# A change to a kernel

A Trainium2 kernel in Tile. Each change is traced through the code before it is run; then its result is given, and at the end why.

## The inputs

From the reference program:

~~~python
D_MODEL = 1024
BATCH = 1
SEQ = 1024
DEPTH = 2
N_MIXERS = 2
N_A_LAYERS = (DEPTH + 1) // 2
N_B_LAYERS = DEPTH // 2
CHUNK = 128
GATE_WIDTH = D_MODEL
GATE_GROUPS = 8
GATE_GROUP_DIM = GATE_WIDTH // GATE_GROUPS
WINDOW_DILATIONS = ((128, 1), (512, 4), (2048, 16))
N_DIL_GROUPS = len(WINDOW_DILATIONS)
ATT_HEADS = 8
HEAD_DIM = 64
ATT_WIDTH = ATT_HEADS * HEAD_DIM
N_BUCKETS = 32
MAX_EXACT = N_BUCKETS // 2
REL_MAX_DISTANCE = max(w for w, _ in WINDOW_DILATIONS)
D_FF = 4 * D_MODEL
EPS = 1e-6
NEG_INF = -1e30
kernel_name = "interleaved_gmlp_dilated_attention_trunk"
_drawn_inputs = setup_inputs
def setup_inputs(seed: int = 0) -> dict:
    key = jax.random.key(seed)
    ks = jax.random.split(key, 16)
    f32 = jnp.float32
    nrm = lambda k, shape, s: jax.random.normal(k, shape, f32) * s
    qkv_cols = 3 * N_DIL_GROUPS * ATT_HEADS * HEAD_DIM
    return {
        "x": jax.random.normal(ks[0], (BATCH, SEQ, D_MODEL), f32),
        "mix_norm_g": 1.0 + nrm(ks[1], (DEPTH, D_MODEL), 0.05),
        "mlp_norm_g": 1.0 + nrm(ks[2], (DEPTH, D_MODEL), 0.05),
        "final_norm_g": 1.0 + nrm(ks[3], (D_MODEL,), 0.05),
        "a_w_in": nrm(ks[4], (N_A_LAYERS, D_MODEL, 2 * GATE_WIDTH), D_MODEL ** -0.5),
        "a_ln_g": 1.0 + nrm(ks[5], (N_A_LAYERS, GATE_WIDTH), 0.05),
        "a_ln_b": nrm(ks[6], (N_A_LAYERS, GATE_WIDTH), 0.02),
        "a_w_s": nrm(ks[7], (N_A_LAYERS, GATE_GROUPS, CHUNK, CHUNK), CHUNK ** -0.5),
        "a_b_s": 1.0 + nrm(ks[8], (N_A_LAYERS, GATE_GROUPS, CHUNK), 0.1),
        "a_w_out": nrm(ks[9], (N_A_LAYERS, GATE_WIDTH, D_MODEL), GATE_WIDTH ** -0.5),
        "b_w_qkv": nrm(ks[10], (N_B_LAYERS, D_MODEL, qkv_cols), D_MODEL ** -0.5),
        "b_w_out": nrm(ks[11], (N_B_LAYERS, ATT_WIDTH, D_MODEL), ATT_WIDTH ** -0.5),
        "rel_bias": nrm(ks[12], (N_BUCKETS, N_DIL_GROUPS * ATT_HEADS), 0.5),
        "w_up": nrm(ks[13], (DEPTH, D_MODEL, D_FF), D_MODEL ** -0.5),
        "w_down": nrm(ks[14], (DEPTH, D_FF, D_MODEL), D_FF ** -0.5),
    }
def setup_inputs(seed=0):
    import zlib
    import numpy as np
    out = dict(_drawn_inputs(seed))
    spreads = {}
    factors = {'a_ln_g': 2.7, 'a_ln_b': 6.621}
    for name, (base, spread) in spreads.items():
        noise = np.random.default_rng([zlib.crc32(name.encode()), seed]).standard_normal(out[name].shape)
        drawn = base * np.exp(spread * noise) if base else spread * noise
        out[name] = __import__('jax').numpy.asarray(drawn.astype(out[name].dtype))
    for name, factor in factors.items():
        out[name] = (out[name] * factor).astype(out[name].dtype)
    return out
~~~

## The kernel

This version passes the check below. Parts that the changes do not touch are left out, as marked.

~~~python
from contextlib import ExitStack, nullcontext
import numpy as np
import concourse.bass as bass
import concourse.tile as tile
from concourse import mybir
from concourse._compat import with_exitstack
from concourse.masks import make_identity
F32 = mybir.dt.float32
F32R = mybir.dt.float32r
AF = mybir.ActivationFunctionType
ALU = mybir.AluOpType
PSUM = bass.MemoryType.PSUM
DRAM = bass.MemoryType.DRAM
P = 128
D = 1024
S = 1024
HALF = 512
KT = D // P
EPS = 1e-6
NEG = 1e30
BIG = 3.0e38
DIL = (1, 4, 16)
VEC = 384
def half(s):
    return slice(s * HALF, (s + 1) * HALF)
def blk(b, n=1):
    return slice(b * P, (b + n) * P)
class Event:
    def __init__(self):
        self.t = None
class Flow:
    def __init__(self):
        self.t, self.side = 0.0, []
    def add(self, gen, after=0.0):
        self.side.append([gen, (None, self.t + after)])
    def pe(self, ns):
        self.t += ns
    def ready(self, s):
        ev, at = s[1]
# ... lines 40 to 48 left out
    def pump(self):
        while True:
            for s in self.side:
                at = self.ready(s)
                if at is not None and at <= self.t:
                    self.step(s)
                    break
            else:
                return
    def run(self, ns):
        self.t += ns
        self.pump()
    def until(self, there):
        while not there():
            at = [a for a in (self.ready(s) for s in self.side) if a is not None]
            self.t = max(self.t, min(at))
            self.pump()
    def drain(self):
        while self.side:
            at = [a for a in (self.ready(s) for s in self.side) if a is not None]
            self.t = max(self.t, min(at))
            self.pump()
ORDER = (1, 2, 0)
COL = 0.422
TRANSPOSE = 115.0
PRIO = 60
WARM = 11
# ... lines 76 to 90 stand in the diff
    ctx.enter_context(tc.manual_schedule(engines={mybir.EngineType.PE}))
    def temp():
        return tpool.tile([P, HALF], F32, tag="t", name="t")
    def spare():
        return tpool.tile([P, HALF], F32, tag="b", name="b", bufs=2)
    def rtemp():
        return tpool.tile([P, HALF], F32R, tag="t", name="tr")
    def slot(shape=(P, S), dtype=F32, name="s"):
# ... lines 99 to 108 stand in the diff
    def pair(name="y"):
        return Pair(slot((P, 2, HALF), F32R, name))
    def wpair(name="wp"):
        return Pair(wpool.tile([P, 2, HALF], F32R, tag="w", name=name))
    def raw():
        return tpool.tile([P, HALF], F32, tag="r", name="r", bufs=4)
    def load(src, t=None):
        src, n = src if isinstance(src, list) else [src], 0
        t = raw() if t is None else t
        for x in src:
            nc.sync.dma_start(t[:, n:n + x.shape[1]], x)
            n += x.shape[1]
        return t[:, 0:n]
    def mm_bank():
        return psm.tile([P, HALF], F32, tag="mm", name="mm")
    def at_bank():
        return psa.tile([P, HALF], F32, tag="at", name="at")
# ... lines 126 to 131 left out
    def transpose(out, src):
        nc.tensor.transpose(out, src, ident)
        flow.pe(TRANSPOSE)
    vec = const.tile([P, 7, KT], F32, name="vec")
    nc.scalar.dma_start(vec, vecs)
    ident = const.tile([P, P], F32, name="ident")
    make_identity(nc, ident)
    ones = const.tile([P, P], F32, name="ones")
    nc.vector.memset(ones, 1.0)
    scalars = small.tile([P, 2], F32, name="scalars", bufs=1)
# ... lines 142 to 154 stand in the diff
        for i in range(2):
            split(hi[:, half(i)], lo[:, half(i)], load(src[:, half(i)]))
        return hi, lo
    def mm(bank, w, cols, x, ks=None):
        hi, lo = w
        n = len(cols)
        for k in range(n) if ks is None else ks:
            c = cols[k]
            flow.until(lambda: len(x) > k)
            matmul(bank, hi[:, c], x[k][0], start=(k == 0), stop=False)
            matmul(bank, hi[:, c], x[k][1], start=False, stop=False)
            matmul(bank, lo[:, c], x[k][0], start=False, stop=(k == n - 1))
            flow.pump()
    KCOLS = [blk(k) for k in range(KT)]
    roots = []
    def rsqrt(src, scale, out=None):
        n = src.shape[1]
        sd = small.tile([P, n], F32, tag="sd", name="sd")
        roots.append(nc.scalar.activation(sd, src, AF.Sqrt, bias=eps, scale=scale).ins)
        v = small.tile([P, n], F32, tag="rv", name="rv")
        nc.vector.tensor_scalar(v, src, scale, EPS, op0=ALU.mult, op1=ALU.add)
# ... lines 176 to 183 left out
    class Square:
        def __init__(self, cols):
            self.cols, self.acc = cols, None
            self.n = cols.stop - cols.start
        def add(self, k):
            sq = temp()[:, 0:self.n]
            nc.scalar.activation(sq, h[k][:, self.cols], AF.Square)
            if k == 0:
                self.acc = sq
                self.parts = [sq]
            elif k < KT - 1:
                nc.gpsimd.tensor_tensor(self.acc, self.acc, sq, op=ALU.add)
            elif self.n < HALF:
                self.parts.append(sq)
            else:
                nc.vector.tensor_tensor(self.acc, self.acc, sq, op=ALU.add)
        def rms(self, out=None):
            ps = at_bank()
# ... lines 202 to 213 left out
    def normed(sq, gi, out):
# ... lines 215 to 217 left out
        for k in range(KT):
            t = temp()
            nc.vector.scalar_tensor_tensor(t, h[k][:, sq.cols], vec[:, gi, k:k + 1], pb, op0=ALU.mult, op1=ALU.mult)
            hi, lo = pair().both()
# ... lines 222 to 228 left out
    def add_h(o, cols, ps):
        x = h[o][:, cols]
        nc.vector.tensor_tensor(x, x, ps, op=ALU.add)
    def both(w, cols, ys, out):
        for s in range(2):
            b = mm_bank()
            mm(b, w, cols, ys[s])
            out(s, b)
    SEVEN = (1, 5, 7, 6, 2, 3, 4)
    def three(bank, w, c, x, start, stop, own=slice(0, HALF), **kw):
# ... lines 239 to 247 stand in the diff
            self.own, self.place = own or raw, place or wpair
            self.w = {}
# ... lines 250 to 257 stand in the diff
            r3 = temp()[:, 0:r[0, 0].shape[1]]
            tt(r3, r[0, 0], r[1, 0], op=ALU.subtract)
            tt(r[1, 0], r[1, 0], r[1, 1], op=ALU.add)
            tt(r[1, 1], r[1, 0], r[0, 0], op=ALU.subtract)
            yield
            self.split(1, r[0, 0])
            tt(r[0, 0], r[0, 1], r[1, 1], op=ALU.subtract)
            yield
            for p, src in ((5, r[1, 0]), (7, r3), (6, r[1, 1]), (2, r[0, 1]), (3, r[0, 0])):
                self.split(p, src)
                yield
    def ahead(w):
        it = w.steps() if w else iter(())
        return lambda: next(it, None)
    def plain(layer, q):
        w = {}
        for j in range(2):
            for i in range(2):
                w[i, j] = wpair().split(load(w_up[layer, q, i, j]))
        return w
    class Terms:
        def __init__(self):
            self.blocks = {(j, s): [] for j in range(2) for s in range(2)}
            self.t = {1: self.blocks[0, 0], 2: self.blocks[1, 0], 3: self.blocks[1, 1], 4: [], 5: [], 6: [], 7: []}
            self.kept = []
        def first(self, sq, gi):
# ... lines 284 to 294 left out
        def second(self, sq, gi):
# ... lines 296 to 298 left out
            tt = nc.vector.tensor_tensor
# ... lines 300 to 322 left out
        def last(self):
# ... lines 324 to 326 left out
    def start_terms(sq, s, gi, terms):
        flow.add((terms.second if s else terms.first)(sq, gi), LAT["sum"])
    vg = {}
    wsh = slot((P, 8, P), F32R, "wsh")
    wsl = slot((P, 8, P), F32R, "wsl")
    rb = slot((P, 8, P), F32, "rb")
    rsb = slot(name="rsb")
    rs = const.tile([P, 8], F32, name="rs")
    ys = [[], []]
    sq = [Square(half(0)), Square(half(1))]
    def load_x(s, k):
# ... lines 338 to 351 stand in the diff
        yield 0
    gate_raw = []
    def gate_loads():
        for i in range(2):
            w3 = spare().rearrange("p (g t) -> p g t", g=4)
            nc.scalar.dma_start(w3, w_s[:, 4 * i:4 * i + 4, :])
            gate_raw.append(w3)
        nc.scalar.dma_start(rb.rearrange("p m t -> p (m t)"), b_s.partition_broadcast(P))
    def gate_weights():
# ... lines 361 to 367 left out
        for i in range(2):
            ps = at_bank()
            for e, w in enumerate((wsh, wsl)):
                matmul(ps, one, w[:, 4 * i:4 * i + 4, :], start=e == 0, stop=e == 1)
            for g in range(4):
                m = 4 * i + g
                nc.vector.scalar_tensor_tensor(rb[:, m, :], ps[:, blk(g)], vec[:, 6, m:m + 1], rb[:, m, :],
                                               op0=ALU.mult, op1=ALU.add)
            yield 1000
    v_done = [Event() for _ in range(8)]
    gated = [Event() for _ in range(8)]
    def spatial():
# ... lines 380 to 385 stand in the diff
            mv = small.tile([P, 2], F32, tag="mv", name="mv")
            nc.vector.bn_aggr(mv, st.rearrange("p a b -> p (a b)"))
# ... lines 388 to 398 stand in the diff
                ps = at_bank()
                for g in range(4):
                    o, m = ps[:, blk(g)], 4 * i + g
                    matmul(o, hi[:, blk(g)], wsh[:, m, :], start=True, stop=False)
                    matmul(o, hi[:, blk(g)], wsl[:, m, :], start=False, stop=False)
                    matmul(o, lo[:, blk(g)], wsh[:, m, :], start=False, stop=True)
                for g in range(4):
                    m = 4 * i + g
                    nc.vector.scalar_tensor_tensor(v[:, blk(m)], ps[:, blk(g)], vec[:, 5, m:m + 1], rb[:, m, :],
# ... lines 408 to 414 stand in the diff
                if (n, f) in banks:
                    if n not in vg:
                        vg[n] = slot(name="vg")
                    gelus.append(nc.scalar.activation(vg[n][:, half(f)], banks.pop((n, f)), AF.Gelu,
                                                      scale=rs[:, n:n + 1]).ins)
            v_done[n].t = v_done[n].t or flow.t
    for gi, chunks in enumerate(((0, 1, 2), (3, 4, 5), (6, 7))):
        banks = {}
        for k in range(KT):
            if gi == 0:
                load_x(0, k)
                if k >= 5:
# ... lines 427 to 434 stand in the diff
                if k == 7:
                    flow.add(gate_weights())
                    for i in range(3):
                        scaled(1, i)
            if gi == 1:
                if k == 0:
                    flow.add(spatial())
                if k < 5:
                    load_x(1, k + 3)
                    scaled(1, k + 3)
            if k == 0:
                for i, n in enumerate(chunks):
                    for f in range(2):
                        banks[n, f] = mm_bank() if 2 * i + f >= 6 - MMB else at_bank()
            order = [(e, i, n, f) for i, n in enumerate(chunks) for f in range(2) for e in range(3)]
# ... lines 450 to 456 stand in the diff
                    flow.pump()
                if k == 7 and e == 2 and f == 1:
                    if i == 0 and gi < 2:
                        sq[gi].rms(rs[:, 4 * gi:4 * gi + 4])
# ... lines 461 to 506 stand in the diff
            hidden[k, what] = dram.tile([P, HALF], F32, tag=f"hid{k}_{what}", name=f"hid{k}_{what}", bufs=1)
        return hidden[k, what]
    def kept(k, terms):
        for what, t in terms.items():
            nc.sync.dma_start(hidden_tile(k, what), t)
    def squared(t, src=None):
        nc.scalar.activation(t, t if src is None else src, AF.Relu)
        nc.scalar.activation(t, t, AF.Square)
    def hidden_terms(q, c11, c21, c12, c22, t2, store=True):
        t3 = spare()
        nc.vector.tensor_tensor(t3, c22, c12, op=ALU.subtract)
        nc.vector.tensor_tensor(c12, c12, c11, op=ALU.subtract)
        if store:
            kept(q, {1: c11, 3: c22, 7: t3, 5: c12})
        nc.vector.tensor_tensor(t2, c22, c12, op=ALU.subtract)
        t4 = spare()
        nc.vector.tensor_tensor(t4, c21, t2, op=ALU.subtract)
# ... lines 524 to 529 stand in the diff
        tiles = [(q, i) for q in range(2) for i in range(2)]
        c = {}
        def held_terms(q):
            hidden_terms(q, c[q, 0, 0], c[q, 1, 0], c[q, 0, 1], c[q, 1, 1], c[q, 0, 0])
        for s in range(2):
            banks = [at_bank() if (n < 2) == (s == 1) else mm_bank() for n in range(4)]
            if s == 0:
                banks = [mm_bank() if n < 3 else at_bank() for n in range(4)]
            order = [(j, k) for j in range(2) for k in range(4)] if s == 0 else [(j, k) for k in range(4) for j in range(2)]
            for n, (j, k) in enumerate(order):
                xs = x.blocks[j, s]
# ... lines 541 to 544 left out
            for b, (q, i) in zip(banks, tiles):
                c[q, i, s] = temp()
                with tc.high_priority(offset=PRIO):
                    squared(c[q, i, s], b)
                if s and i and q == 0:
                    held_terms(q)
            if s == 0:
                w = up_weights(2)
                for _ in w.steps():
# ... lines 554 to 560 stand in the diff
            a = mm_bank()
            product(a, w[1], x.t[1])
            if q > 2:
                more()
            u = temp()
            evacuated = nc.scalar.activation(u, a, AF.Copy).ins
            if q == 2:
                with tc.issue_after(evacuated):
# ... lines 569 to 575 left out
            c22 = temp()
            evacuated = nc.scalar.activation(c22, d, AF.Copy).ins
# ... lines 578 to 594 left out
            emptied = nc.vector.tensor_tensor(c22, c22, e, op=ALU.add).ins
# ... lines 596 to 607 left out
            c11 = temp()
# ... lines 609 to 611 left out
            c12 = temp()
# ... lines 613 to 616 left out
            c21 = temp()
            nc.vector.tensor_tensor(c21, u, e, op=ALU.add)
            squared(c21)
            if q < 14:
                hidden_terms(q, c11, c21, c12, c22, u)
            elif q == 14:
                held = hidden_terms(q, c11, c21, c12, c22, u, False)
            else:
                kept(q, {(0, 0): c11, (1, 0): c21, (0, 1): c12, (1, 1): c22})
# ... lines 626 to 732 stand in the diff
    bvec = dram.tile([8, 3, VEC], F32, name="bvec", bufs=1)
    def bias_rows():
        for g in range(3):
            oh = temp()
            nc.scalar.dma_start(oh[0:33, 0:VEC], onehot[:, g, :])
            yield 12000
            ps = at_bank()
            matmul(ps[0:8, 0:VEC], tab[:, 8 * g:8 * g + 8], oh[0:33, 0:VEC], passes=4, start=True, stop=True)
# ... lines 741 to 743 left out
    def value_weights(r, place=None):
# ... lines 745 to 751 left out
    mlp(0, terms, first, [(half(s), begin_attention) for s in range(2)])
    ys = nxt
# ... lines 754 to 767 left out
        src = rev[:, 0:2 * w]
# ... lines 769 to 777 left out
    def own(t, g):
        return t if g == 0 else t.rearrange("p (q r) -> p q r", r=DIL[g])
# ... lines 780 to 783 left out
    U = []
# ... lines 785 to 826 left out
        src = vd[i // 4][:, i % 4]
# ... lines 828 to 839 left out
    def place(g, kb):
        return (kb % 2, kb // 2) if g == 1 else (kb // 4, kb % 4)
# ... lines 842 to 851 left out
        hi, lo = u.V[part][:, :, 0:4:3, :], u.V[part][:, :, 1:3, :]
        with tc.high_priority(offset=PRIO):
# ... lines 854 to 856 left out
        first = u.left == 1
        yield LAT["v"]
        (u.v_first if first else u.v).t = flow.t
# ... lines 860 to 862 left out
        u.V, u.left = None, 2
        u.bias = bias_tile(u.hp, g)
        load = lambda m: weight(w_qkv[3 * (u.hp * 3 + g) + m])
# ... lines 866 to 913 left out
        at = [0, keys[0][1] * P]
        return keys, at, at[1] + keys[1][1] * P
    def scores(u, j):
        keys, at, width = geometry(u.g, j)
# ... lines 918 to 926 left out
        ps = []
# ... lines 928 to 939 left out
    def turned(u, j, ps, last=False):
        _, _, width = geometry(u.g, j)
# ... lines 942 to 952 left out
        keys, at, _ = geometry(u.g, j)
        parts = {}
# ... lines 955 to 1014 left out
        u, n0, pts, at = U[-1], len(seq) - 4, {}, {0: ts}
        def pair(x):
            yield (u.v if x else u.v_first), 0
            if x == 0:
                u.N = slot(name="N")
            for j in (2 * x, 2 * x + 1):
                values(u, j, pts[j])
            valued[u.hp, x].t = flow.t
        yield 600
        at[1] = begin(n0 + 1)
# ... lines 1025 to 1051 left out
        quick = tc.high_priority(offset=PRIO)
# ... lines 1053 to 1061 left out
        d2 = small.tile([P, 4, 2], F32, tag="d2", name="d2", bufs=2)
# ... lines 1063 to 1099 left out
        with tc.high_priority(offset=PRIO):
# ... lines 1101 to 1111 left out
        hi, lo = pair("o").both()
# ... lines 1113 to 1139 left out
    sq = [Square(half(0)), Square(half(1))]
    terms = Terms()
# ... lines 1142 to 1190 left out
def _onehot():
    e = np.zeros((33, 3, VEC), np.float32)
    rel = np.arange(VEC) - (P - 1)
# ... lines 1194 to 1198 left out
def _stationary(w):
    k, m = w.shape
    return np.ascontiguousarray(w.reshape(k // P, P, m // P, P).transpose(2, 1, 0, 3).reshape(m // P, P, k))
def kernel(**inputs):
    import concourse.bacc as bacc
    from concourse.bass_utils import run_bass_kernel_spmd
    a = {n: np.asarray(v) for n, v in inputs.items()}
    col = lambda v: np.asarray(v).reshape(KT, P).T
    w_in = a["a_w_in"][0]
    qkv = a["b_w_qkv"][0].reshape(D, 3, 3, 4, P).transpose(0, 3, 2, 1, 4).reshape(D, 36 * P)
# ... lines 1209 to 1219 stand in the diff
        "w_vt": vt,
        "w_bo": a["b_w_out"][0].reshape(4, P, D),
        "rel": a["rel_bias"],
        "w_up": up,
        "w_dn": dn[..., 0:15, :].reshape(2, 4, 2, 2, P, 15 * P),
        "w_dl": dn[..., 15, :].transpose(0, 1, 4, 2, 3, 5).reshape(2, 4, P, HALF),
        "vecs": np.stack([col(a["mix_norm_g"][0]), col(a["mlp_norm_g"][0]), col(a["mix_norm_g"][1]),
                          col(a["mlp_norm_g"][1]), col(a["final_norm_g"]), col(a["a_ln_g"][0]),
# ... lines 1228 to 1234 stand in the diff
        maps[f"in_{name}"] = v
        args.append(nc.dram_tensor(f"in_{name}", v.shape, mybir.dt.from_np(v.dtype), kind="ExternalInput").ap())
    args.append(nc.dram_tensor("outT", (D, S), F32, kind="ExternalOutput").ap())
    with tile.TileContext(nc) as tc:
        trunk(tc, *args)
    r = run_bass_kernel_spmd(nc, [maps], core_ids=[0])
    return np.ascontiguousarray(r.results[0]["outT"].T).reshape(1, S, D)
~~~

## The check

Each version is built for the chip and then run in the instruction-level simulator with its race detector on. The run must end, and the outputs must be finite and agree with the reference within bounds. A version can fail by a data race, a semaphore race, a deadlock, NaN or inf, wrong values, a read of memory that it has not written, or a refusal by the build. The simulator fills memory that was never written with NaN and refuses most reads of bytes that still belong to an earlier tile. Tile gives a tile its slot at its first write; tiles of one tag take their slots in the order in which the code first writes them, while other ready work may be reordered; a deadlock over slots is found when the kernel is built.

## Change 1, to the kernel above

~~~diff
--- before.py
+++ after.py
@@ -76,15 +76,15 @@
 MMB = 3
 LAT = dict(sum=2600.0, rms=2600.0, tile=1600.0, gate=8500.0, soft=4200.0, turn=3800.0, fe=1300.0, v=2000.0, qk=2700.0, merge=2600.0, out=700.0, fex=3.0, ve=1600.0, vd=6000.0)
 @with_exitstack
-def trunk(ctx: ExitStack, tc: tile.TileContext, xT, w_u, w_v, w_o, w_s, b_s, w_qkv, w_vt, w_bo, rel,
+def trunk(ctx: ExitStack, tc: tile.TileContext, xT, w_u, w_v, w_on, w_ol, w_s, b_s, w_qkv, w_vt, w_bo, rel,
           w_up, w_dn, w_dl, vecs, onehot, outT):
     nc = tc.nc
     flow = Flow()
     const = ctx.enter_context(tc.tile_pool(name="const", bufs=1))
-    slots = ctx.enter_context(tc.tile_pool(name="slots", bufs=28))
+    slots = ctx.enter_context(tc.tile_pool(name="slots", bufs=40))
     wpool = ctx.enter_context(tc.tile_pool(name="wpool", bufs=8))
     tpool = ctx.enter_context(tc.tile_pool(name="tpool", bufs=8))
-    small = ctx.enter_context(tc.tile_pool(name="small", bufs=4))
+    small = ctx.enter_context(tc.tile_pool(name="small", bufs=3))
     psm = ctx.enter_context(tc.tile_pool(name="psm", bufs=MMB, space=PSUM))
     psa = ctx.enter_context(tc.tile_pool(name="psa", bufs=8 - MMB, space=PSUM))
     dram = ctx.enter_context(tc.tile_pool(name="dram", bufs=2, space=DRAM))
@@ -99,10 +99,10 @@
         return slots.tile(list(shape), dtype, tag="s", name=name)
     class Pair:
         def __init__(self, t):
-            self.hi, self.lo = t[:, 0, :], t[:, 1, :]
-        def split(self, src):
+            self.hi, self.lo = t if isinstance(t, tuple) else (t[:, 0, :], t[:, 1, :])
+        def split(self, src, engine=None):
             n = src.shape[1]
-            split(self.hi[:, 0:n], self.lo[:, 0:n], src)
+            split(self.hi[:, 0:n], self.lo[:, 0:n], src, engine)
             return self
         def both(self):
             return self.hi, self.lo
@@ -142,13 +142,13 @@
     eps, warm = scalars[:, 0:1], scalars[:, 1:2]
     nc.vector.memset(eps, EPS)
     nc.scalar.activation(warm, eps, AF.Copy)
-    h = [const.tile([P, S], F32, name=f"h{k}") for k in range(KT)]
+    h = [slot(name="h") for k in range(KT)]
     idle = psa.tile([P, HALF], F32, tag="at", name="idle")
     for _ in range(WARM):
         nc.tensor.matmul(idle[:, 0:P], ones, ones, start=True, stop=True)
-    def split(hi, lo, src):
+    def split(hi, lo, src, engine=None):
         nc.scalar.activation(hi, src, AF.Copy)
-        nc.vector.tensor_tensor(lo, src, hi.bitcast(F32), op=ALU.subtract)
+        (engine or nc.vector).tensor_tensor(lo, src, hi.bitcast(F32), op=ALU.subtract)
     def weight(src):
         lo = wpool.tile([P, D], F32R, tag="w", name="wlo")
         hi = wpool.tile([P, D], F32R, tag="w", name="whi")
@@ -239,9 +239,10 @@
         matmul(bank, w.hi[:, c], x.hi[:, own], start=start, stop=False, **kw)
         matmul(bank, w.hi[:, c], x.lo[:, own], start=False, stop=False, **kw)
         matmul(bank, w.lo[:, c], x.hi[:, own], start=False, stop=stop, **kw)
-    def product(bank, w, xs, more=False):
-        for k, x in enumerate(xs):
-            three(bank, w, blk(k), x, not more and k == 0, k == len(xs) - 1, skip_group_check=True)
+    def product(bank, w, xs, more=False, n=None):
+        for k in range(n or len(xs)):
+            flow.until(lambda: len(xs) > k)
+            three(bank, w, blk(k), xs[k], not more and k == 0, k == (n or len(xs)) - 1, skip_group_check=True)
             flow.pump()
     class Weights:
         def __init__(self, src, own=None, place=None):
@@ -250,8 +251,19 @@
             self.r = {ij: load(src(*ij), self.own()) for ij in ((1, 0), (1, 1), (0, 0), (0, 1))}
         def __getitem__(self, p):
             return self.w[p]
-        def split(self, p, src):
-            self.w[p] = self.place().split(src)
+        def split(self, p, src, engine=None):
+            self.w[p] = self.place().split(src, engine)
+        def combine(self):
+            r, tt = self.r, nc.gpsimd.tensor_tensor
+            s2, s4, r3 = spare(), spare(), self.own()
+            tt(r3, r[0, 0], r[1, 0], op=ALU.subtract)
+            tt(r[1, 0], r[1, 0], r[1, 1], op=ALU.add)
+            tt(s2, r[1, 0], r[0, 0], op=ALU.subtract)
+            tt(s4, r[0, 1], s2, op=ALU.subtract)
+            self.src = {1: r[0, 0], 3: s4, 2: r[0, 1], 5: r[1, 0], 7: r3, 6: s2, 4: r[1, 1]}
+        def parts(self, ps):
+            for p in ps:
+                self.split(p, self.src[p], None if p in (1, 3, 2) else nc.gpsimd)
         def steps(self):
             r, tt = self.r, nc.gpsimd.tensor_tensor
             self.split(4, r[1, 1])
@@ -338,14 +350,35 @@
         nc.sync.dma_start(h[k][:, half(s)], xT[k * P:(k + 1) * P, half(s)])
     def scaled(s, k):
         x, g = h[k][:, half(s)], vec[:, 0, k:k + 1]
-        hi, lo = pair().both()
+        y = pair()
+        hi, lo = y.both()
         if (s, k) == (0, 0):
             nc.vector.tensor_scalar(hi, x, g, None, op0=ALU.mult)
         else:
             nc.scalar.activation(hi, x, AF.Copy, scale=g)
         nc.vector.scalar_tensor_tensor(lo, x, g, hi.bitcast(F32), op0=ALU.mult, op1=ALU.subtract)
-        ys[s].append((hi, lo))
+        ys[s].append(y)
         sq[s].add(k)
+    def x_combine(k):
+        for o in (k, k + 4):
+            nc.scalar.activation(h[o], h[o], AF.Copy, scale=vec[:, 0, o:o + 1])
+        y = [h[o][:, half(s)] for o in (k, k + 4) for s in range(2)]
+        tt = nc.gpsimd.tensor_tensor
+        tt(y[0], y[1], y[0], op=ALU.subtract)
+        tt(y[1], y[3], y[1], op=ALU.subtract)
+        tt(y[3], y[3], y[0], op=ALU.subtract)
+        tt(y[2], y[2], y[3], op=ALU.subtract)
+    def x_terms():
+        for p, k in [(5, k) for k in range(4)] + [(7, k) for k in range(4)] + [(p, k) for k in range(4) for p in (6, 4)]:
+            if (p, k) == (6, 1):
+                yield v_done[7], 0
+            y = h[k if p in (5, 7) else k + 4][:, half(p in (7, 6))]
+            if (p, k) == (4, 3):
+                t = temp()
+                nc.gpsimd.tensor_copy(t, y)
+                y = t
+            xs[p].append(pair("x").split(y, nc.gpsimd if p in (7, 4) else None))
+            yield XT
     def spread_rms(s):
         pb = spread(rs[:, 4 * s:4 * s + 4])
         nc.scalar.activation(rsb[:, half(s)], pb, AF.Copy)
@@ -380,6 +413,8 @@
         for n in range(8):
             yield v_done[n], 600
             v = vg[n]
+            quick = tc.high_priority(offset=PRIO // 2) if n > 0 else nullcontext()
+            quick.__enter__()
             st = small.tile([P, 2, 6], F32, tag="bn", name="bn")
             for i in range(2):
                 nc.vector.bn_stats(st[:, i, :], v[:, i * HALF:(i + 1) * HALF])
@@ -388,11 +423,13 @@
             r = rsqrt(mv[:, 1:2], 1.0)
             parts = []
             for i in range(2):
-                t, hi, lo = temp(), rtemp(), rtemp()
+                hi, lo = rtemp(), rtemp()
                 c = slice(i * HALF, (i + 1) * HALF)
-                nc.vector.tensor_scalar(t, v[:, c], mv[:, 0:1], r, op0=ALU.subtract, op1=ALU.mult)
+                t = v[:, c]
+                nc.vector.tensor_scalar(t, t, mv[:, 0:1], r, op0=ALU.subtract, op1=ALU.mult)
                 split(hi, lo, t)
                 parts.append((hi, lo))
+            quick.__exit__(None, None, None)
             yield LAT["gate"]
             for i in range(2):
                 hi, lo = parts[i]
@@ -408,7 +445,8 @@
                                                    op0=ALU.mult, op1=ALU.add)
                 yield 500
             gated[n].t = flow.t
-    gelus = []
+    gelus, last_w = [], []
+    XT = 400.0
     def v_out(banks, chunks):
         for n in chunks:
             for f in range(2):
@@ -427,8 +465,13 @@
                     load_x(1, k - 5)
             if gi == 0:
                 scaled(0, k)
-            with tc.issue_after(roots[0] if k == 1 else gelus[5]) if gi == 1 and k else nullcontext():
-                w = weight(w_v[k])
+            if gi < 2:
+                with tc.issue_after(roots[0] if k == 1 else gelus[5]) if gi == 1 and k else nullcontext():
+                    w = weight(w_v[k])
+            else:
+                for i in range(3) if k == 0 else range(k + 2, min(k + 3, KT)):
+                    last_w.append(weight(w_v[i]))
+                w = last_w[k]
             if gi == 0:
                 if k == 5:
                     gate_loads()
@@ -450,7 +493,7 @@
             if gi == 0 and k == 0:
                 order.sort(key=lambda t: (t[0], t[3]))
             for e, i, n, f in order:
-                x, c = ys[n // 4][k], blk(n % 4)
+                x, c = ys[n // 4][k].both(), blk(n % 4)
                 matmul(banks[n, f], x[e == 1][:, c], w[e == 2][:, half(f)], start=(k == 0 and e == 0),
                        stop=(k == 7 and e == 2))
                 if e == 2:
@@ -461,46 +504,24 @@
                         flow.add(spread_rms(gi), 4000)
                     else:
                         v_out(banks, chunks[:i + 1])
-    def u_out(m, s, ps):
-        t = temp()
-        nc.vector.tensor_tensor(t, ps, rsb[:, half(s)], op=ALU.mult)
+            if gi == 2 and k == 0:
+                xs = {1: ys[0][0:4], 2: ys[0][4:8], 3: ys[1][4:8], 4: [], 5: [], 6: [], 7: []}
+            if gi == 1 and k > 3:
+                with tc.issue_after(gelus[5]):
+                    x_combine(k - 4)
+            if gi == 2 and k == 0:
+                first_u = Weights(lambda i, j: w_u[0, i, j], temp)
+                first_u.combine()
+            if gi == 2 and k == 3:
+                flow.add(x_terms())
+    def u_out(q, i, s, src, t=None):
+        m, t = q + 4 * i, temp() if t is None else t
+        flow.until(lambda: gated[4 * s + 3].t is not None)
+        (nc.vector if q == 3 or (i, s) == (0, 0) else nc.gpsimd).tensor_tensor(t, src, rsb[:, half(s)], op=ALU.mult)
         nc.scalar.activation(t, t, AF.Gelu)
         for b in range(4):
-            x = vg[4 * s + b][:, blk(m)]
-            nc.vector.tensor_tensor(x, x, t[:, blk(b)], op=ALU.mult)
-    def u_split(s):
-        out = []
-        for m in range(8):
-            hi, lo = pair().both()
-            for b in range(4):
-                split(hi[:, blk(b)], lo[:, blk(b)], vg[4 * s + b][:, blk(m)])
-            out.append((hi, lo))
-        return out
-    us = []
-    for tiles in ((0, 1, 2), (3,), (4,), (5, 6, 7)):
-        w = [weight(w_u[m]) for m in tiles]
-        for s in range(2):
-            for i, m in enumerate(tiles):
-                b = mm_bank()
-                mm(b, w[i], KCOLS, ys[s])
-                flow.until(lambda: gated[4 * s + 3].t is not None)
-                u_out(m, s, b)
-            if tiles[-1] == 7:
-                us.append(u_split(s))
-    sq = [Square(half(0)), Square(half(1))]
-    terms = Terms()
-    for tiles in ((0, 1), (2,), (3,), (4, 5, 6, 7)):
-        w = [weight(w_o[m]) for m in tiles]
-        for s in range(2):
-            for i, m in enumerate(tiles):
-                b = mm_bank()
-                mm(b, w[i], KCOLS, us[s])
-                add_h(m, half(s), b)
-                sq[s].add(m)
-            if tiles[-1] == 7:
-                start_terms(sq[s], s, 1, terms)
-                if s == 0:
-                    first = [plain(0, q) for q in range(2)]
+            nc.vector.tensor_tensor(t[:, blk(b)], t[:, blk(b)], vg[4 * s + b][:, blk(m)], op=ALU.mult)
+        return t
     hidden = {}
     def hidden_tile(k, what):
         if (k, what) not in hidden:
@@ -524,6 +545,115 @@
         if store:
             kept(q, {2: c21, 6: t2, 4: t4})
         return {1: c11, 3: c22, 7: t3, 5: c12, 2: c21, 6: t2, 4: t4}
+    class Down:
+        def __init__(self, w, wl, n):
+            self.w, self.wl, self.n = w, wl, n
+            self.order = [n - 1, *range(n - 1)]
+            self.x = {k: {} for k in self.order}
+            self.u, self.xe = {}, {}
+            self.todo = [(t % 4, range(max(0, t - 3), min(t, n - 1) + 1)) for t in range(n + 3)]
+            self.fetch = {t: k for t, k in enumerate(self.order) if t > 1}
+            if n < 4:
+                self.todo = [(0, range(2)), (1, range(3)), (2, range(3)), (3, range(3)), (0, range(2, 3))]
+                self.fetch = {1: 1}
+            self.end = len(self.todo) - 1
+            self.final = {a: t for t, (a, _) in enumerate(self.todo)}
+        def weights(self, t, **kw):
+            a, ks = self.todo[t]
+            runs = []
+            for k in (self.order[i] for i in ks):
+                if runs and k == runs[-1][1]:
+                    runs[-1][1] += 1
+                else:
+                    runs.append([k, k + 1])
+            return Weights(lambda i, j: [self.w[a, i, j][:, lo * P:hi * P] for lo, hi in runs], **kw)
+        def take(self, k, src, which, engine=None):
+            for p in which:
+                self.x[k][p] = pair("hx").split(src[p], engine)
+        def early(self, which):
+            src = {}
+            for n, p in enumerate(which):
+                if n % 2 == 0:
+                    two = slot((P, 2, HALF), F32, "hr")
+                src[p] = load(hidden_tile(0, p), two[:, n % 2, :])
+            self.take(0, src, which, None)
+        def inputs(self, t, which):
+            if t in self.fetch:
+                k = self.fetch[t]
+                self.take(k, {p: load(hidden_tile(k, p), temp()) for p in which}, which)
+        def run(self, w, side=iter(())):
+            for t, (a, ks) in enumerate(self.todo):
+                hs = {(i, s): h[a + 4 * i][:, half(s)] for i in range(2) for s in range(2)}
+                wn = None
+                if t < self.end:
+                    wn = self.weights(t + 1, **(dict(own=temp, place=pair) if t == self.end - 1 else {}))
+                more = ahead(wn)
+                more()
+                def xs(p):
+                    return [self.x[self.order[k]][p] for k in ks]
+                def add(i, s, src, engine=nc.vector):
+                    return engine.tensor_tensor(hs[i, s], hs[i, s], src, op=ALU.add).ins
+                def then(evacuated, p):
+                    with tc.issue_after(evacuated) if t < 3 else nullcontext():
+                        more()
+                        self.inputs(t + 1, (p,))
+                    next(side, None)
+                if t == self.end - 1:
+                    self.ends(0)
+                a_ = mm_bank()
+                product(a_, w[1], xs(1))
+                if a not in self.u:
+                    self.u[a] = spare() if t < 2 else temp()
+                    more()
+                    nc.scalar.activation(self.u[a], a_, AF.Copy)
+                    self.inputs(t + 1, (1,))
+                else:
+                    more()
+                    nc.vector.tensor_tensor(self.u[a], self.u[a], a_, op=ALU.add)
+                    self.inputs(t + 1, (1,))
+                next(side, None)
+                d = at_bank()
+                product(d, w[5], xs(5))
+                then(add(1, 1, d), 5)
+                e = at_bank()
+                product(e, w[7], xs(7))
+                then(add(1, 1, e), 7)
+                if t == self.end - 1:
+                    self.ends(1)
+                b = at_bank()
+                product(b, w[6], xs(6))
+                then(nc.vector.tensor_tensor(self.u[a], self.u[a], b, op=ALU.add).ins, 6)
+                product(a_, w[2], xs(2), True)
+                then(add(0, 0, a_), 2)
+                product(d, w[3], xs(3), True)
+                self.emptied = add(0, 1, d)
+                then(self.emptied, 3)
+                if t == self.final[a]:
+                    for i, s in ((1, 1), (0, 1)):
+                        add(i, s, self.u[a], nc.gpsimd)
+                product(e, w[4], xs(4), True)
+                then(add(1, 0, e), 4)
+                if t == self.final[a]:
+                    add(1, 0, self.u[a], nc.gpsimd)
+                w = wn
+        def ends(self, s):
+            if s == 0:
+                self.we = [pair("we").split(load(self.wl[a], temp())) for a in range(4)]
+            for j in range(2) if self.n > 3 else ():
+                self.xe[j, s] = pair("xe").split(load(hidden_tile(self.n, (j, s)), temp()))
+        def close(self, last):
+            for cols, after in last:
+                s, n = cols.start // HALF, cols.stop - cols.start
+                own = slice(cols.start - s * HALF, cols.stop - s * HALF)
+                sq = Square(cols)
+                for o in range(8):
+                    b = mm_bank()
+                    for j in range(2):
+                        three(b[:, 0:n], self.we[o % 4], blk(2 * (o // 4) + j), self.xe[j, s], j == 0, j == 1, own)
+                        flow.pump()
+                    add_h(o, cols, b[:, 0:n])
+                    sq.add(o)
+                after(sq)
     def mlp(layer, x, first, last):
         def up_weights(q):
             return Weights(lambda i, j: w_up[layer, q, i, j])
@@ -554,7 +684,7 @@
                     pass
         x.rest()
         for q in range(2, 16):
-            down = Down(layer) if q == 15 else None
+            down = Down(w_dn[layer], w_dl[layer], 15) if q == 15 else None
             wn = down.weights(0) if down else up_weights(q + 1)
             more = ahead(wn)
             more()
@@ -626,107 +756,122 @@
             w = wn
         down.run(w)
         down.close(last)
-    class Down:
-        def __init__(self, layer):
-            self.layer = layer
-            self.order = [14, *range(14)]
-            self.x = {k: {} for k in self.order}
-            self.u = {}
-            self.todo = [(t % 4, range(max(0, t - 3), min(t, 14) + 1)) for t in range(18)]
-        def weights(self, t, **kw):
-            a, ks = self.todo[t]
-            runs = []
-            for k in (self.order[i] for i in ks):
-                if runs and k == runs[-1][1]:
-                    runs[-1][1] += 1
-                else:
-                    runs.append([k, k + 1])
-            return Weights(lambda i, j: [w_dn[self.layer, a, i, j][:, lo * P:hi * P] for lo, hi in runs], **kw)
-        def take(self, k, src, which):
-            for p in which:
-                self.x[k][p] = pair("hx").split(src[p])
-        def early(self, which):
-            src = {}
-            for n, p in enumerate(which):
-                if n % 2 == 0:
-                    two = slot((P, 2, HALF), F32, "hr")
-                src[p] = load(hidden_tile(0, p), two[:, n % 2, :])
-            self.take(0, src, which)
-        def inputs(self, t, which):
-            k = self.order[t] if t < 15 else 0
-            if k:
-                self.take(k, {p: load(hidden_tile(k, p), temp()) for p in which}, which)
-        def run(self, w):
-            for t, (a, ks) in enumerate(self.todo):
-                hs = {(i, s): h[a + 4 * i][:, half(s)] for i in range(2) for s in range(2)}
-                wn = None
-                if t < 17:
-                    wn = self.weights(t + 1, **(dict(own=temp, place=pair) if t == 16 else {}))
-                more = ahead(wn)
+    def x_again(a):
+        for o in (a, a + 4) if a < 4 else ():
+            h[o] = slot(name="h")
+            nc.sync.dma_start(h[o], xT[blk(o)])
+    def gated_product():
+        w = first_u
+        w.parts((1, 3, 2, 5, 7, 6, 4))
+        late = []
+        for q in range(4):
+            down = Down(w_on, w_ol, 3) if q == 3 else None
+            wn = down.weights(0) if down else Weights(lambda i, j: w_u[q + 1, i, j])
+            more = ahead(wn)
+            if q > 0:
                 more()
-                def xs(p):
-                    return [self.x[self.order[k]][p] for k in ks]
-                def add(i, s, src, engine=nc.vector):
-                    return engine.tensor_tensor(hs[i, s], hs[i, s], src, op=ALU.add).ins
-                def then(evacuated, p):
-                    with tc.issue_after(evacuated) if t < 3 else nullcontext():
-                        more()
-                        self.inputs(t + 1, (p,))
-                if t == 16:
-                    self.ends(0)
-                a_ = mm_bank()
-                product(a_, w[1], xs(1))
-                if t < 4:
-                    self.u[a] = spare() if t < 2 else temp()
+            a = mm_bank()
+            product(a, w[1], xs[1], n=4)
+            if q > 0:
+                more()
+            u = temp()
+            nc.scalar.activation(u, a, AF.Copy)
+            if q == 0:
+                d2 = mm_bank()
+                product(d2, w[3], xs[3], n=4)
+                a2 = mm_bank()
+                product(a2, w[2], xs[2], n=4)
+                c11 = temp()
+                nc.vector.tensor_tensor(c11, u, a2, op=ALU.add)
+                u_out(q, 0, 0, c11, c11)
+            if down:
+                down.take(2, held, SEVEN[:4])
+            d = at_bank()
+            product(d, w[5], xs[5], n=4)
+            if q > 0:
+                more()
+            for f in late:
+                f()
+            late = []
+            c22 = temp()
+            evacuated = nc.scalar.activation(c22, d, AF.Copy).ins
+            if q == 0:
+                with tc.issue_after(evacuated):
                     more()
-                    nc.scalar.activation(self.u[a], a_, AF.Copy)
-                    self.inputs(t + 1, (1,))
-                else:
+            if down:
+                down.take(2, held, SEVEN[4:])
+            e = at_bank()
+            product(e, w[7], xs[7], n=4)
+            with tc.issue_after(evacuated):
+                more()
+            nc.vector.tensor_tensor(c22, c22, e, op=ALU.add)
+            if down:
+                down.early(SEVEN[:4])
+            b = at_bank()
+            product(b, w[6], xs[6], n=4)
+            if q > 0:
+                more()
+            nc.vector.tensor_tensor(u, u, b, op=ALU.add)
+            nc.vector.tensor_tensor(c22, c22, u, op=ALU.add)
+            if q == 0:
+                c12 = temp()
+                nc.vector.tensor_tensor(c12, u, d2, op=ALU.add)
+                nc.vector.tensor_tensor(c12, c12, d, op=ALU.add)
+            elif q < 3:
+                u_out(q, 1, 1, c22, c22)
+            if down:
+                down.early(SEVEN[4:])
+                x_again(0)
+            if q > 0:
+                product(a, w[2], xs[2], True, 4)
+                more()
+                c11 = u_out(q, 0, 0, a)
+                product(d, w[3], xs[3], True, 4)
+                more()
+                c12 = temp()
+                nc.vector.tensor_tensor(c12, u, d, op=ALU.add)
+                if q < 3:
+                    u_out(q, 0, 1, c12, c12)
+            product(e, w[4], xs[4], True, 4)
+            with tc.issue_after(evacuated):
+                for _ in range(5 if q == 0 else 1):
                     more()
-                    nc.vector.tensor_tensor(self.u[a], self.u[a], a_, op=ALU.add)
-                    self.inputs(t + 1, (1,))
-                d = at_bank()
-                product(d, w[5], xs(5))
-                then(add(1, 1, d), 5)
-                e = at_bank()
-                product(e, w[7], xs(7))
-                then(add(1, 1, e), 7)
-                if t == 16:
-                    self.ends(1)
-                b = at_bank()
-                product(b, w[6], xs(6))
-                then(nc.vector.tensor_tensor(self.u[a], self.u[a], b, op=ALU.add).ins, 6)
-                product(a_, w[2], xs(2), True)
-                then(add(0, 0, a_), 2)
-                product(d, w[3], xs(3), True)
-                then(add(0, 1, d), 3)
-                if t >= 14:
-                    for i, s in ((1, 1), (0, 1)):
-                        add(i, s, self.u[a], nc.gpsimd)
-                product(e, w[4], xs(4), True)
-                then(add(1, 0, e), 4)
-                if t >= 14:
-                    add(1, 0, self.u[a], nc.gpsimd)
-                w = wn
-        def ends(self, s):
-            if s == 0:
-                self.xe = {}
-                self.we = [pair("we").split(load(w_dl[self.layer, a], temp())) for a in range(4)]
-            for j in range(2):
-                self.xe[j, s] = pair("xe").split(load(hidden_tile(15, (j, s)), temp()))
-        def close(self, last):
-            for cols, after in last:
-                s, n = cols.start // HALF, cols.stop - cols.start
-                own = slice(cols.start - s * HALF, cols.stop - s * HALF)
-                sq = Square(cols)
-                for o in range(8):
-                    b = mm_bank()
-                    for j in range(2):
-                        three(b[:, 0:n], self.we[o % 4], blk(2 * (o // 4) + j), self.xe[j, s], j == 0, j == 1, own)
-                        flow.pump()
-                    add_h(o, cols, b[:, 0:n])
-                    sq.add(o)
-                after(sq)
+            c21 = temp()
+            nc.vector.tensor_tensor(c21, u, e, op=ALU.add)
+            if q < 3:
+                u_out(q, 1, 0, c21, c21)
+            if q == 0:
+                def finish_first(t=(c11, c21, c12, c22, u)):
+                    u_out(0, 0, 1, t[2], t[2])
+                    u_out(0, 1, 1, t[3], t[3])
+                    hidden_terms(0, *t)
+                late.append(finish_first)
+            elif q == 1:
+                hidden_terms(q, c11, c21, c12, c22, u)
+            elif q == 2:
+                held = hidden_terms(q, c11, c21, c12, c22, u, False)
+            w = wn
+        def left():
+            cs = {(1, 1): c22, (0, 1): c12, (1, 0): c21, (0, 0): c11}
+            def out(*at):
+                with tc.issue_after(down.emptied):
+                    u_out(3, *at, cs[at], cs[at])
+            def keep(*at):
+                down.xe[at] = pair("xe").split(cs[at])
+            plan = {2: (x_again, 1), 8: (out, 1, 1), 9: (x_again, 2), 10: (out, 0, 1), 12: (out, 1, 0), 14: (keep, 0, 0),
+                    15: (keep, 1, 1), 16: (x_again, 3), 17: (keep, 0, 1), 19: (keep, 1, 0)}
+            for n in range(20):
+                if n in plan:
+                    plan[n][0](*plan[n][1:])
+                yield
+        down.run(w, left())
+        down.close([(half(s), begin_mlp) for s in range(2)])
+    terms, first = Terms(), []
+    def begin_mlp(sq):
+        start_terms(sq, sq.cols.start // HALF, 1, terms)
+        if not first:
+            first.extend(plain(0, q) for q in range(2))
+    gated_product()
     tab = small.tile([33, 24], F32, name="tab", bufs=1)
     nc.vector.memset(tab[32:33, :], NEG)
     nc.scalar.dma_start(tab[0:32, :], rel)
@@ -1209,11 +1354,13 @@
     vt = a["b_w_qkv"][0].reshape(D, 3, 3, 4, P)[:, 2].transpose(0, 2, 1, 3)[:, :, ORDER, :].reshape(KT, P, 3, HALF).transpose(2, 0, 1, 3)
     up = a["w_up"].reshape(2, 2, 4, P, 2, 16, P).transpose(0, 5, 4, 1, 3, 2, 6).reshape(2, 16, 2, 2, P, HALF)
     dn = a["w_down"].reshape(2, 2, 16, P, 2, 4, P).transpose(0, 5, 4, 1, 3, 2, 6)
+    wo = a["a_w_out"][0].reshape(2, 4, P, 2, 4, P).transpose(4, 3, 0, 2, 1, 5)
     arrays = {
         "xT": a["x"][0].T,
-        "w_u": _stationary(w_in[:, :D]),
+        "w_u": w_in[:, :D].reshape(2, 4, P, 2, 4, P).transpose(4, 3, 0, 2, 1, 5).reshape(4, 2, 2, P, HALF),
         "w_v": w_in[:, D:].reshape(KT, P, D),
-        "w_o": _stationary(a["a_w_out"][0]),
+        "w_on": wo[..., 0:3, :].reshape(4, 2, 2, P, 3 * P),
+        "w_ol": wo[..., 3, :].transpose(0, 3, 1, 2, 4).reshape(4, P, HALF),
         "w_s": a["a_w_s"][0].transpose(2, 0, 1),
         "b_s": a["a_b_s"][0].reshape(1, D),
         "w_qkv": _stationary(qkv),
@@ -1228,7 +1375,7 @@
                           col(a["a_ln_b"][0])], axis=1),
         "onehot": _onehot(),
     }
-    nc = bacc.Bacc("TRN2", target_bir_lowering=False, num_devices=1)
+    nc = bacc.Bacc("TRN2", target_bir_lowering=False, num_devices=1, dynamic_dma_scratch_size=128)
     maps, args = {}, []
     for name, v in arrays.items():
         v = np.ascontiguousarray(v)
~~~

### Trace

1. The hunks in order:
- Signature: `w_o` becomes `w_on, w_ol`; slots 28 to 40, small 4 to 3.
- `Pair` and `split` take an engine; `h` moves from `const` to tag "s".
- `product` takes `n`; `Weights` gains `combine` and `parts`.
- `scaled` keeps Pairs; `x_combine` and `x_terms` are new.
- `spatial` normalises `v` in place, at higher priority.
- The last w_v group is fetched ahead; `u_out` works on q, i, s.
- `Down` is generalised to n = 15 or 3, with a side generator.
- `x_again`, `gated_product` and `begin_mlp` replace the direct products.
- Host arrays are re-cut; DMA scratch is set to 128.

2. Space, per partition. New: slots 40 x 4096 = 163840, wpool 8 x 4096 = 32768, "t" 8 x 2048 = 16384, "b" 4096, "r" 8192; together 225280. The Trainium skill's SBUF page gives 224 KiB active, 229376, so 4096 remain, or 3968 if the scratch is 128 bytes per partition. Visible const and small: vec 224, ident 512, ones 512, rs 32, tab 96, and small tiles of tens of bytes, about 1.7 KiB. The old sum was 114688 + 32768 (h) + 61440 = 208896 of about 212,800, leaving about 3,900, and `small` now has fewer buffers. Some `small` tiles are on unprinted lines, so the total cannot be finished, but the visible part fits.

3. Is the algebra of `x_combine` that of `hidden_terms`? With B11..B22 = y[0], y[1], y[2], y[3]: y[0] = B12-B11, y[1] = B22-B12, y[3] = B22-(B12-B11), y[2] = B21-y[3]. `hidden_terms` gives 5: c12-c11, 7: c22-c12, 6: c22-that, 4: c21-t2. `half(p in (7, 6))` and `h[k if p in (5, 7) else k + 4]` select exactly these. xs[1], xs[2], xs[3] are B11, B21, B22. `combine` yields the same seven sources as `steps`, with s2 and s4 replacing overwritten r tiles and r[1,1] kept for 4.

4. Is anything reading `h` after it is overwritten? `scaled(1, 7)` is traced at gi 1, k 4, ahead of `x_combine(0)` in that trip. Later readers use `x_again` tiles. In `run`, `hs` is built at each trip's start; the side generator advances seven times per trip, so x_again(1), (2), (3) at 2, 9 and 16 fall in trips 0, 1 and 2, before trips 1, 2 and 3. x_again(0) is in q == 3. These close.

5. Host shapes. w_u is (4,2,2,P,512) in (q, m half, k half, p, k·c), like `up`. `w_on` has 3P columns; `w_ol` is (4,P,512) with block 2i+j, which `blk(2 * (o // 4) + j)` reads. For n = 3, order is [2,0,1]; `todo` covers a = 0 in trips 0 and 4, the rest once; k = 2 is taken from `held`, 0 by `early`, 1 by `fetch`, and 3 by `keep`. `final` for n = 15 gives trips 14 to 17, as the old `t >= 14`.

6. Operands. GPSIMD cannot touch PSUM. `u_out` uses vector when q == 3 or (i, s) == (0, 0); the only PSUM source is `u_out(q, 0, 0, a)`. The other sources are SBUF temps. `split` on gpsimd, the x_combine operations and the final adds of `u` are all SBUF.

7. Slots of tag "s" while x_terms runs. h 8, wsh, wsl, rb, rsb 4, ys 16, vg 8: 36. The four (5,k) pairs make 40. (7,k) takes the slots of ys[1][0:4], whose last readers are the gi 2 matmuls; each frees h[k]. That leaves 36. (6,0),(4,0) then free h[4]: 37; after k = 1, 38; after k = 2, 39; (6,3) makes 40. (4,3) would need a slot while h[7] is still its source, but `nc.gpsimd.tensor_copy(t, y)` lets h[7] go first.

8. Slots in q == 3 and `run`. xs pairs are freed product by product before each `take` and `early`. In run: hx 21, h 6, vg and rsb 9 make 36; after the last `out`, 27; four xe and h 7,8 make 33; four `we` 37; the seven weight pairs of trip 3 arrive while two hx leave per product. It stays under 40.

9. Temps, 8 of tag "t". `first_u` holds five in gi 2, leaving three; spatial's lo of i = 1 then waits for the matmuls of i = 0, which need only hi and lo of i = 0. No cycle there. In q == 3 held 5, r3, u and c22 make 8, and `take` frees some.

10. The tight place is n = 7 of spatial. At q = 1, u, c11, c21, c12, c22 of q 0 stay until `finish_first`, and r3 of the next weights makes six. If `hi, lo` of n = 7 come before the new u, two slots remain and i = 0 can run; `flow.until` on gated[7] places its matmuls before finish_first, with only products a and d in between, neither waiting for u. If u came first, only one slot would remain, lo could not be placed, and r3's release sits behind `evacuated`, later in order: a deadlock.

11. Which order? One `three` costs 512 x 3 x 0.422 = 648. A spatial round is about 18 such units, 16 of them main work. From the start of gi 1, n = 7 would start near unit 1 + 7 x 16 = 113, less the side PE work of gate_weights, rms and spread, perhaps two or three units. Product a of q = 1 ends at 48 + 32 + 28 + 4 = 112. So the start falls near 110, just before u. The flow lines that fix this exactly are left out, so the margin is narrow but not shown to be missed.

12. PSUM banks: q = 0 uses three mm banks a, d2, a2; later q only a. At-banks d, e, b with spatial's one fit five. PE order stays as written and Tile orders bank accesses. Issue contexts contain no yield. `spare` holds s2, s4, then t3, t4, then u[0], u[1], in disjoint spans. `hidden` tiles are reused with tracked dependencies.

13. Weighing: values, shapes and engines agree, and the slot counts close, with `nc.gpsimd.tensor_copy(t, y)` closing the closest one. The remaining risk is a build-time deadlock over "t" at n = 7, next a space refusal. The forecast is a pass.

Verdict before the run: it passes the check (chance of passing: 68 in 100).

### Result

The version passed the check. It also gave the right result on a Trainium2 chip.

## Why change 1 passed

A near version deadlocked:

~~~text
DeadlockException: Deadlock detected!
Tile tr_1682 (needed by I-1685, InstTensorTensor from kernel.py::151) is waiting for a slot of tag 't' of pool 'tpool' (bufs=8); all of that tag's slots are held by t_1413, t_1476, t_1548, t_1585, t_1617, t_1636, t_1680, tr_1681.
Tile wp_1801 (needed by I-1802, InstActivation from kernel.py::150) is waiting for a slot of tag 'w' of pool 'wpool' (bufs=8); all of that tag's slots are held by wp_1384, wp_1473, wp_1545, wp_1563, wp_1580, wp_1633, wp_1698, wp_1717.
[cut]
~~~

From that version to this one (the hunks that bear on the fault; 19 others are left out):

~~~diff
--- before.py
+++ after.py
@@ -427,9 +424,11 @@
             parts = []
             for i in range(2):
-                t, hi, lo = temp(), rtemp(), rtemp()
+                hi, lo = rtemp(), rtemp()
                 c = slice(i * HALF, (i + 1) * HALF)
-                nc.vector.tensor_scalar(t, v[:, c], mv[:, 0:1], r, op0=ALU.subtract, op1=ALU.mult)
+                t = v[:, c]
+                nc.vector.tensor_scalar(t, t, mv[:, 0:1], r, op0=ALU.subtract, op1=ALU.mult)
                 split(hi, lo, t)
                 parts.append((hi, lo))
+            quick.__exit__(None, None, None)
             yield LAT["gate"]
             for i in range(2):
~~~

The tightest place is tag `t` when `spatial` runs its last chunk beside q == 1 of `gated_product`. Five tiles of q == 0 (`u, c11, c21, c12, c22`) live until `finish_first`, and the next weights' `r3 = temp()` makes six of eight. `hi, lo = rtemp(), rtemp()` fills eight exactly, and `t = v[:, c]` normalises in place, so i = 0 can finish and its matmuls free both tiles.

The near version wrote `t, hi, lo = temp(), rtemp(), rtemp()`, one more. Its message shows this: six `t` tiles, then t_1680 and tr_1681 held, and tr_1682 waiting for a slot; it is needed by I-1685, a tensor_tensor, likely the subtraction in `split`. t_1680 and tr_1681 cannot be released until that lo exists, and `finish_first` cannot release the five before the last chunk is done, because its `u_out` calls read `vg[7]`; the sixth, `r3`, is last read by the split of p = 7, likely the one waiting for wp_1801, and the `w` tiles held are read by products that PE runs after the last chunk's matmuls; so the wait closes on itself. The six are likely those named: t_1636 follows wp_1633 as `r3` follows `self.split(4, r[1, 1])`, though t_1476 and t_1548 also come three after a wp tile, and the message names neither the chunk nor the variables. wp_1801's wait is likely part of the same cycle. The rule comes from the message: a tag has `bufs=8` slots, and a tile waits until one is free.

The kernel before the change also took three per half, but there its direct products kept one `t` tile per `u_out`, not five across a loop. Other near lines differ too; no run isolates this one.

The trace in hindsight. The forecast was right. Step 10 decided it: five tiles plus `r3` make six, so `hi, lo` fit in the two slots left. The near version's holder list agrees, with no seventh tile before t_1680, which also supports step 10's order of `hi, lo` ahead of the new u. Step 11 rested on left-out flow lines, as it said: 48 + 32 + 28 + 4 = 112 and 1 + 7 x 16 = 113 recount, but its "near 110" is an estimate. The result settles that doubt for this build, and the space doubt of step 2, whose total could not be finished. The case where u comes first is not run.

To carry over. When a change keeps several tiles of one tag alive across loop trips, count them at the moment a side generator takes its own tiles of that tag, and check that its first step can finish with the slots left.
